# A change to a kernel

A Trainium2 kernel in raw Bass. Each change is traced through the code before it is run; then its result is given, and at the end why.

## The inputs

From the reference program:

~~~python
D_MODEL = 1024
BATCH = 1
SEQ = 512
DEPTH = 2
N_MIXERS = 2
HEAD_DIM = 64
A_Q_HEADS = 12
A_KV_HEADS = 4
A_GROUP = A_Q_HEADS // A_KV_HEADS
WINDOW = 128
BLOCK = 128
SPAN = BLOCK + 2 * WINDOW
B_HEADS = 12
GRID_W = 64
NB_ROWS_MAX = 8
NB_COLS = 16
MEM_HEADS = 4
MEM_LEN = 256
N_BUCKETS = 32
MAX_DISTANCE = 128
D_FF = -(-8 * D_MODEL // (3 * 256)) * 256
RMS_EPS = 1e-6
A_IN = (A_Q_HEADS + 2 * A_KV_HEADS + MEM_HEADS) * HEAD_DIM
B_IN = (3 * B_HEADS + MEM_HEADS) * HEAD_DIM
MIX_WIDTH = (A_Q_HEADS + MEM_HEADS) * HEAD_DIM
NEG = -1e30
DEPTH_2 = 1
CHUNK = 64
RWKV_HEAD_DIM = 64
RWKV_WIDTH = D_MODEL
RWKV_HEADS = RWKV_WIDTH // RWKV_HEAD_DIM
CONV_WIDTH = D_MODEL
CONV_KERNEL = 31
DECAY_LORA = D_MODEL // 16
A_LORA = D_MODEL // 16
V_LORA = D_MODEL // 32
G_LORA = D_MODEL // 8
D_FF_2 = -(-8 * D_MODEL // (3 * 256)) * 256
N_IN_COLS = 3 * RWKV_WIDTH + 2 * CONV_WIDTH + 2 * D_MODEL
LN_EPS = 1e-5
GN_EPS = 64e-5
_drawn_inputs = setup_inputs
def setup_inputs(seed=0):
    out = dict(first_inputs(seed))
    for name, value in second_inputs(seed + 1).items():
        if name != "x":
            out[name + "_2"] = value
    return out
def setup_inputs(seed=0):
    import zlib
    import numpy as np
    out = dict(_drawn_inputs(seed))
    spreads = {}
    factors = {'sink_a': 8.0,
     'post_ffn_norm_2': 3.04,
     'decay_w1_2': 3.373,
     'decay_w2_2': 3.676,
     'gn_w_2': 4.063,
     'gn_b_2': 48.262,
     'conv_b_2': 8.0,
     'conv_ln_b_2': 36.916,
     'conv_ln_w_2': 5.798}
    for name, (base, spread) in spreads.items():
        noise = np.random.default_rng([zlib.crc32(name.encode()), seed]).standard_normal(out[name].shape)
        drawn = base * np.exp(spread * noise) if base else spread * noise
        out[name] = __import__('jax').numpy.asarray(drawn.astype(out[name].dtype))
    for name, factor in factors.items():
        out[name] = (out[name] * factor).astype(out[name].dtype)
    return out
~~~

## The kernel

This version passes the check below. Parts that the changes do not touch are left out, as marked.

~~~python
import numpy as np
import concourse.bass as bass
from concourse import mybir
from contextlib import ExitStack
P = 128
D = 1024
KD = D // P
TOK = 512
NT = TOK // P
HD = 64
HEADS = 12
MEM = 256
# ... lines 13 to 41 left out
    half = np.arange(P) // HD
# ... lines 43 to 45 left out
    half, exact = 16, 8
# ... lines 47 to 84 left out
    def __init__(self, src, kc, scale=None, split=False, by_side=False):
        self.src, self.kc, self.scale, self.split, self.by_side = src, kc, scale, split, by_side
class Linear:
    def __init__(self, name, version, per_group):
        self.name, self.version, self.per_group = name, version, per_group
        self.panels = []
def build(nc, t, out, scratch):
# ... lines 92 to 95 left out
    with ctx:
# ... lines 97 to 100 left out
        sg = Signals()
        base = 16512
# ... lines 103 to 110 left out
        ident = take("ident", [P, P])
# ... lines 112 to 116 left out
        ones_col = take("ones_col", [P, 8])
        eps = take("eps", [P, 8])
        tok_stat = take("tok_stat", [P, 2, 8])
# ... lines 120 to 134 left out
        x_res = take("x_res", [P, KD, TOK])
# ... lines 136 to 138 left out
        w_hi = [take(f"w_hi{i}", [P, KD, P], f32r) for i in range(2)]
        w_lo = [take(f"w_lo{i}", [P, KD, P], f32r) for i in range(2)]
# ... lines 141 to 144 left out
        h_hi = take("h_hi", [P, KD, TOK], f32r)
        h_lo = take("h_lo", [P, KD, TOK], f32r)
# ... lines 147 to 166 left out
        mix_out = at("mix_out", [P, KD, TOK], big)
        mix_sq = at("mix_sq", [P, KD, TOK], big + unit)
        pre_sq = at("pre_sq", [P, KD, TOK], big + 2 * unit)
# ... lines 170 to 181 left out
        u_r, u_k, u_v, u_w, u_kk, u_b = (at(f"u_{n}", [P, KD, TOK], big + i * unit)
                                         for i, n in enumerate(("r", "k", "v", "w", "kk", "b")))
# ... lines 184 to 209 left out
        end = max(ro, ffo + 8192, so + 12288 + 3072 + 2048, big + 98304 + 768 + 2048)
        assert end <= nc.sbuf_usable_end, (end, nc.sbuf_usable_end)
        ps = ctx.enter_context(nc.psum_tensor("ps", [P, 8, 512], f32))
        def vec(name, c, i=0):
            v = (V0[name] + i) * KD + c
            return vecs[:, v:v + 1]
# ... lines 216 to 219 left out
        def linear(name, version, per_group=1):
# ... lines 221 to 268 left out
        for scaled in (0, 1):
# ... lines 270 to 285 left out
        L = {}
# ... lines 287 to 299 left out
        used, hi_done, lo_done = sg["panel_used"], sg["w_hi_ready"], sg["w_lo_ready"]
        loaded = [sg[f"raw_loaded{i}"] for i in range(4)]
        bank_free = [sg[f"bank_free{i}"] for i in range(4)]
        hh, hl = sg["h_hi_ready"], sg["h_lo_ready"]
# ... lines 304 to 369 left out
        PAIRED = ("gu0", "q1", "gu1", "lora", "rwkv_out", "gu2")
# ... lines 371 to 384 left out
        split_slot = oldest_first(lambda p: (0, 1, 2, 3) if wide(p) else (0, 1))
# ... lines 386 to 390 left out
        loaded_at, count = [], [0] * 4
# ... lines 392 to 394 left out
        def freed(eng, g):
            eng.wait_ge(bank_free[g % 4], g // 4 + 1)
# ... lines 397 to 477 left out
        vec_loads.append((vec_rows[:, 2, :], taps_rows[0:P, :]))
        vec_loads.append((vec_rows[0:TAPS * KD - P, 3, :], taps_rows[P:TAPS * KD, :]))
        FIRST_LOADS = len(set(VECS[:16]))
# ... lines 481 to 486 stand in the diff
        T_KK = KD
        T_GATE = T_KK + KD
        r0 = L["rwkv_out"].g0
# ... lines 490 to 598 left out
        def _(pool):
# ... lines 600 to 631 left out
            def attention(layer):
# ... lines 633 to 638 left out
                        w = ul[i]["w"]
                        nc.gpsimd.tensor_copy(score[:, i % SCORE_BUFFERS, w:w + 1], ul[i]["sink"]).then_inc(sg["sink_put"], 1)
# ... lines 641 to 647 stand in the diff
                    put_sink(i)
                    if i % 8 == 7 and i > 15:
# ... lines 650 to 656 stand in the diff
                    scale_raw(0, 3)
# ... lines 658 to 674 stand in the diff
            attention(1)
            add_residual("out1", mix_out)
# ... lines 677 to 683 stand in the diff
            split_lo(L["conv_in"].p0 + 4)
# ... lines 685 to 724 left out
            for c in range(1, KD):
                pool.wait_ge(sg["y_scaled"], c + 1)
                nc.gpsimd.tensor_tensor(u_r[:, c, :], u_r[:, c, :], u_v[:, c, :], ALU.add).then_inc(sg["y_bonus"], 1)
            for c in range(KD):
                if c % 2 == 0:
                    split_lo(L["rwkv_out"].p0 + c // 2 + 4)
                pool.wait_ge(sg["z_sig"], 2 * (c + 1))
                nc.gpsimd.tensor_tensor(u_b[:, c, :], u_b[:, c, :], u_w[:, c, :], ALU.mult).then_inc(sg["conv_gated"], 1)
# ... lines 733 to 739 stand in the diff
        def _(act):
            nxt = [0]
            n = {"std": 0, "sq": 0, "ffn": 0}
            own = [0]
            def link(ins):
                own[0] += 1
                ins.then_inc(sg["act_own"], 1)
                act.wait_ge(sg["act_own"], own[0])
            def split_hi(upto):
# ... lines 749 to 764 left out
            def split_hi_half(name):
# ... lines 766 to 772 left out
                nc.scalar.activation(w_hi[split_slot[p]][:, 0:4, :], raw[:, raw_slot[p], 0:4, :], ACT.Copy).then_inc(sg["w_hi_half"], 1)
            def rows_high(bank, j0, j1):
# ... lines 775 to 783 stand in the diff
                    act.wait_ge(used, last)
                    if not (name in BEFORE_NORM and i == l.groups - 1):
                        split_hi(last + 2 + more)
                    yield i, (l.g0 + i) % 4
            def copy_out(name, dst, scale=1.0):
                for i, b in groups(name):
                    nc.scalar.activation(dst(i), ps[:, b, 0:dst(i).free_size()], ACT.Copy,
                                         scale=scale).then_inc(bank_free[b], 1)
# ... lines 792 to 799 left out
            def std(which=0, blocks=NT):
                n["std"] += 1
                act.wait_ge(sg["sums_done"], n["std"])
                nc.scalar.activation(tok_stat[:, 0, 0:blocks], ps[:, 4, 0:blocks], ACT.Sqrt, scale=1.0 / D,
                                     bias=eps[:, which:which + 1]).then_inc(sg["std_ready"], 1)
# ... lines 805 to 816 left out
            def prenorm_late(version, x_count, gain, name, permuted=False):
                act.wait_ge(used, last_reader[version - 1])
                for c in range(KD):
                    act.wait_ge(sg["x_new"], x_count + c + 1)
                    x, hi = x_res[:, c, :], h_hi[:, c, :]
                    if permuted:
                        x = x.rearrange("p (r c) -> p c r", c=GRID_C)
                        hi = hi.rearrange("p (c r) -> p c r", r=GRID_R)
                    nc.scalar.activation(hi, x, ACT.Copy, scale=gain(c)).then_inc(hh, 1)
                    nc.scalar.activation(pre_sq[:, c, :], x_res[:, c, :], ACT.Square).then_inc(sg["pre_sq"], 1)
                split_hi(L[name].p0 + (5 if name in PAIRED else 3))
                std()
            def evac_squares(name, dst, sq, permuted=False):
                for i, b in groups(name):
                    src, d, q = ps[:, b, :], dst[:, i, :], sq[:, i, :]
                    if permuted:
                        src = src.rearrange("p (c r) -> p r c", r=GRID_R)
                        d, q = (v.rearrange("p (r c) -> p r c", c=GRID_C) for v in (d, q))
                    nc.scalar.activation(q, src, ACT.Square).then_inc(sg["post_sq"], 1)
                    nc.scalar.activation(d, src, ACT.Copy).then_inc(bank_free[b], 1)
# ... lines 837 to 842 stand in the diff
                    if i % 2 == 0:
                        n["ffn"] += 1
                        freed(act, L["gu" + tag].g0 + i)
                        nc.scalar.activation(silu[:, f % 2, :], silu[:, f % 2, :], ACT.Silu).then_inc(sg["silu_ready"], 1)
                        if i == 0:
                            split_hi(L["gu" + tag].p0 + 6)
                    else:
                        act.wait_ge(sg["hid_ready"], n["ffn"])
                        nc.scalar.activation(hid_hi[:, f, :], hid[:, f % 2, :], ACT.Copy).then_inc(sg["hid_hi_ready"], 1)
                evac_squares("down" + tag, h_out, h_sq)
                std()
            def attention(layer):
                b0 = NU * layer
                ul = U[layer]
                def out_of(i):
                    if not turned_by_act(i):
                        return
                    u = ul[i]
                    act.wait_ge(sg["t_done"], b0 + i + 1)
                    if i >= PT_BUFFERS:
                        act.wait_ge(sg["pv_done"], b0 + i - PT_BUFFERS + 1)
                    for dst, src in turned_parts(u, i):
                        last = nc.scalar.activation(dst, src, ACT.Copy)
                    last.then_inc(sg["pt_by_act"], 1)
# ... lines 867 to 878 stand in the diff
                sinks_put = 0
                for i, u in enumerate(ul):
                    b = i % SCORE_BUFFERS
                    total = row_sum[:, u["tile"] % 4, 2 * u["blk"] + u["e"]:2 * u["blk"] + u["e"] + 1]
                    if i % 8 == 0 and i >= 32:
                        act.wait_ge(sg["o_spread"], 8 * layer + u["tile"] - 3)
                    act.wait_ge(sg["max_done"], b0 + i + 1)
                    if u["bias"] is None:
                        nc.scalar.activation(score[:, b, 0:u["w"]], ps[:, i % 4, 0:u["w"]], ACT.Exp,
                                             bias=row_max[:, b:b + 1], accum_out=total
                                             ).then_inc(sg["exp_done"], 1)
                    else:
# ... lines 891 to 894 left out
                        nc.scalar.activation(score[:, b, 0:w], score[:, b, 0:w], ACT.Exp, scale=-1.0,
                                             bias=row_max[:, b:b + 1], accum_out=total
# ... lines 897 to 957 left out
            act.wait_ge(hl, 2 * KD)
            for c in range(KD):
                nc.scalar.activation(pre_sq[:, c, :], x_res[:, c, :], ACT.Square).then_inc(sg["pre_sq"], 1)
# ... lines 961 to 963 left out
            weights_only("k0")
# ... lines 965 to 975 stand in the diff
            weights_only("qm1")
# ... lines 977 to 983 stand in the diff
            for k in range(KD):
                r = raw[:, raw_slot[p], k, :]
# ... lines 986 to 992 stand in the diff
                if c == 6:
# ... lines 994 to 996 left out
            act.wait_ge(used, last_reader[7])
# ... lines 998 to 1016 left out
            for i, b in groups("rkv"):
                which, c = RKV_ORDER[i // KD], i % KD
                nc.scalar.activation((u_r, u_k, u_v)[which][:, c, :], ps[:, b, :], ACT.Copy,
                                     scale=omu[:, which, c:c + 1]).then_inc(sg["rkv_own_part"], 1)
            def silu_of(c):
                act.wait_ge(sg["conv_scaled"], c + 1)
                nc.scalar.activation(u_w[:, c, :], u_kk[:, c, :], ACT.Silu, scale=vec("conv_ln_w_2", c),
                                     bias=vec("conv_ln_b_2", c)).then_inc(sg["t_ready"], 1)
# ... lines 1025 to 1035 left out
            def kk_norm_of(p):
                act.wait_ge(sg["kk_sums"], p + 1)
                if p >= 2:
                    act.wait_ge(sg["kk_rec"], p - 1)
# ... lines 1040 to 1046 stand in the diff
                act.wait_ge(sg["w_sig"], KD)
                act.wait_ge(sg["rk_kept"], 1)
# ... lines 1049 to 1098 left out
            for m, (kind, i) in enumerate(products):
                for half in range(2):
# ... lines 1101 to 1121 left out
                    if kind in ("v", "bk", "triT", "lv", "u") or (kind == "tri" and half == 1):
                        act.wait_ge(sg["product_done"], 2 * m + half + 1)
                        for dst, src in parts(kind, half, i, bank):
                            ins = nc.scalar.activation(dst, src, ACT.Copy)
# ... lines 1126 to 1137 left out
            for c in range(KD):
                if c == 1:
                    split_hi(L["rwkv_out"].p0 + 4)
                if c % 2 == 0:
# ... lines 1142 to 1155 stand in the diff
                nc.scalar.activation(out_s[:, i, 0:512], ps[:, i, :], ACT.Copy).then_inc(sg["out_ready0"], 1)
        @block.vector
        def _(dve):
            n = {"rms": 0, "spread": 0, "hid": 0, "step": 0, "post": 0, "gate": 0, "pre": 0, "scaled": 0}
            own = [0]
            def link(ins):
# ... lines 1162 to 1186 stand in the diff
                    else:
                        nc.vector.tensor_tensor(lo, a, hi, ALU.subtract).then_inc(hl, 1)
            def x_low_of_chunk(gain, c):
                dve.wait_ge(sg["x_hi_ready"], c + 1)
                nc.vector.scalar_tensor_tensor(x_lo[:, c, :], x_res[:, c, :], gain(c), x_hi[:, c, :].bitcast(f32),
                                               ALU.mult, ALU.subtract).then_inc(sg["x_lo_ready"], 1)
# ... lines 1193 to 1199 stand in the diff
                    hi, lo = (v.rearrange("p (c r) -> p c r", r=GRID_R) for v in (hi, lo))
                nc.vector.scalar_tensor_tensor(lo, x, gain(c), hi, ALU.mult, ALU.subtract).then_inc(hl, 1)
            def keep_spread(permuted=False, width=TOK):
                spread()
                kept, row = spread_s[:, 0:width], ps[:, 5, 0:width]
                if permuted:
                    kept = kept.rearrange("p (c r) -> p c r", r=GRID_R)
                    row = row.rearrange("p (r c) -> p c r", c=GRID_C)
                nc.vector.tensor_copy(kept, row).then_inc(sg["r_copied"], 1)
                n["copies"] = n.get("copies", 0) + 1
                dve.wait_ge(sg["r_copied"], n["copies"])
# ... lines 1211 to 1221 left out
            def sum_pre(c):
                n["pre"] += 1
                dve.wait_ge(sg["pre_sq"], n["pre"])
                if c:
                    acc = ps[:, 6, :]
                    a = pre_sq[:, 0, :] if c == 1 else acc
                    o = pre_sq[:, 0, :] if c == KD - 1 else acc
                    ins = nc.vector.tensor_tensor(o, pre_sq[:, c, :], a, ALU.add)
                    if c < KD - 1:
                        link(ins)
                    else:
                        ins.then_inc(sg["pre_sum"], 1)
            def residual(post, late=None, permuted=False):
                if post:
                    name, src, sq, gain = post
# ... lines 1237 to 1239 left out
                for c in range(KD + 3):
                    if post and c < KD:
# ... lines 1242 to 1245 left out
                        if c == 0:
                            dve.wait_ge(sg["post_scaled"], n["scaled"])
                            if name == "out2":
                                dve.wait_ge(sg["x_in_again"], 16)
                            nc.vector.tensor_tensor(x_res[:, 0, :], x_res[:, 0, :], src[:, 0, :], ALU.add
                                                    ).then_inc(sg["x_new"], 1)
                    if 3 <= c < KD + 3 and late:
                        low_of_chunk(late[0], x_res, late[1], c - 3, permuted)
# ... lines 1254 to 1260 stand in the diff
            def ffn(post, version, gain, tag):
                prenorm_late(post, version, gain)
                l = L["gu" + tag]
                def low_of(f):
                    dve.wait_ge(sg["hid_hi_ready"], n["hid"] + f + 1)
                    nc.vector.tensor_tensor(hid_lo[:, f, :], hid[:, f % 2, :], hid_hi[:, f, :].bitcast(f32),
                                            ALU.subtract).then_inc(sg["hid_lo_ready"], 1)
# ... lines 1268 to 1297 left out
                def out_of(i):
                    if turned_by_act(i):
                        return
                    dve.wait_ge(sg["t_done"], b0 + i + 1)
                    if i >= PT_BUFFERS:
                        dve.wait_ge(sg["pv_done"], b0 + i - PT_BUFFERS + 1)
                    for dst, src in turned_parts(ul[i], i):
                        last = nc.vector.tensor_copy(dst, src)
                    last.then_inc(sg["pt_by_dve"], 1)
# ... lines 1307 to 1365 left out
                nc.vector.tensor_copy(x_res[:, c, :], ps[:, 4 + c % 4, :]).then_inc(sg["x_new"], 1)
# ... lines 1367 to 1561 left out
            for m, (kind, i) in enumerate(products):
                for half in range(2):
# ... lines 1564 to 1592 left out
                    elif kind == "bonus":
# ... lines 1594 to 1596 left out
                        if i == 1 and half == 1:
                            dve.wait_ge(sg["y_std"], 1)
                            nc.vector.reciprocal(y_rstd[:, 0:48], y_var[:, 0:48]).then_inc(sg["y_rec"], 1)
                    elif kind == "ys" and half == 1 and not no_state(kind, i, half):
                        dve.wait_ge(sg["product_done"], 2 * m + 2)
                        link(nc.vector.tensor_tensor(state[:, :, :], state[:, :, :], heads(bank, whole), ALU.add))
# ... lines 1603 to 1613 stand in the diff
            nc.vector.reciprocal(y_rstd[:, 48:64], y_var[:, 48:64]).then_inc(sg["y_rec"], 1)
            dve.wait_ge(sg["rows_hi"], 5)
            nc.vector.tensor_tensor(rows_lo[0:16, 3 * P:], ps[0:16, Y_ROW_BANK, 3 * P:], rows_hi[0:16, 3 * P:].bitcast(f32),
                                    ALU.subtract).then_inc(sg["y_rows_lo"], 1)
# ... lines 1618 to 1658 left out
        def _(pe):
            n = {"sum": 0, "hid": 0, "post": 0, "t": 0, "copies": 0, "sq": 0, "step": 0, "out": 0, "pre": 0}
            def chunk_sums(src, first, last, blocks=NT):
                for j in range(blocks):
                    ins = nc.tensor.matmul(ps[:, 4, j:j + 1], src[:, j * P:(j + 1) * P], ones_col[:, 0:1],
                                           start=(first and j == 0), stop=(last and j == blocks - 1))
                if last:
                    n["sum"] += 1
                    ins.then_inc(sg["sums_done"], 1)
# ... lines 1668 to 1675 left out
            reader = []
# ... lines 1677 to 1685 left out
            def residual(sq):
                n["step"] += KD - 2
                pe.wait_ge(sg["sum_step"], n["step"])
                chunk_sums(sq[:, 0, :], True, False)
                n["out"] += KD
                pe.wait_ge(sg["post_sq"], n["out"])
# ... lines 1692 to 1698 stand in the diff
                        pe.wait_ge(sg["x_lo_ready"], k + 1)
# ... lines 1700 to 1707 stand in the diff
                        return m_hi[:, k, :], m_lo[:, k, :]
                    return h_hi[:, k, :], h_lo[:, k, :]
                f = DOWN_SPLIT[q] + k
                if i == 0:
# ... lines 1712 to 1723 stand in the diff
                    freed(pe, l.g0 + i - 4)
                pe.wait_ge(hi_done, l.p0 + 2)
                pe.wait_ge(lo_done, l.p0 + 2)
# ... lines 1727 to 1733 stand in the diff
                        last.then_inc(sg["pair_half"], 1)
            def project(name, width=TOK, between=None, within=None, gates_read=None, begun=False):
                l = L[name]
                if name in PAIRED and not begun:
                    pair_start(name)
                    for k in range(KD):
# ... lines 1740 to 1746 stand in the diff
                    for q in range(l.per_group):
                        p = l.p0 + i * l.per_group + q
# ... lines 1749 to 1752 left out
                        else:
                            pe.wait_ge(hi_done, p + 1)
                            pe.wait_ge(lo_done, p + 1)
                        for k in range(pan.kc):
                            if within and k == 4 and i in within:
                                within[i]()
# ... lines 1759 to 1769 stand in the diff
            IDLE_BANK = 7
            def keep_clock(width, times=1):
                for _ in range(times):
                    nc.tensor.matmul(ps[:, IDLE_BANK, 0:width], ident[:, :], vecs[:, 0:width], start=True, stop=True)
            def attention(layer):
                b0 = NU * layer
                v0 = 3 if layer == 0 else 6
# ... lines 1777 to 1806 left out
                def with_values(k):
# ... lines 1808 to 1813 left out
                    for j in range(count):
                        for e in range(2):
                            off, m, v = ul[k + e]["v"][j]
                            ins = nc.tensor.matmul(
# ... lines 1818 to 1835 left out
            def pre_sums():
# ... lines 1837 to 1851 stand in the diff
            def values(name, width=TOK, between=None):
                l = L[name]
                def turn(c):
                    freed(pe, l.g0 + c)
                    if V_FIRST[name] + c == 2:
                        pe.wait_ge(sg["x_new"], KD)
                    if V_FIRST[name] + c >= 2:
                        pe.wait_ge(sg["v_placed"], V_FIRST[name] + c - 1)
                    bank = 4 + 2 * (c % 2)
                    for w, (w0, m) in enumerate(V_WINDOWS[name]):
                        last = nc.tensor.transpose(ps[0:m, bank + w // 4, (w % 4) * P:(w % 4 + 1) * P],
                                                   v_chunk[c % 2][:, w0:w0 + m], ident[:, :])
                    last.then_inc(sg["v_turned"], 1)
                project(name, width, between={**(between or {}), **{i: (lambda c=i - 1: turn(c)) for i in range(1, l.groups)}})
                turn(l.groups - 1)
# ... lines 1867 to 1911 left out
            project("k0")
            values("v0")
# ... lines 1914 to 1921 stand in the diff
            project("qm1")
# ... lines 1923 to 2167 left out
            for c in range(KD + 3):
# ... lines 2169 to 2174 left out
                if c >= 3:
# ... lines 2176 to 2187 stand in the diff
                                                   x_res[:, 4 * half + q, i * P:(i + 1) * P], ident[:, :])
# ... lines 2189 to 2220 left out
~~~

## The check

Each version is built for the chip and then run in the instruction-level simulator with its race detector on. The run must end, and the outputs must be finite and agree with the reference within bounds. A version can fail by a data race, a semaphore race, a deadlock, NaN or inf, wrong values, a read of memory that it has not written, or a refusal by the build. The simulator fills memory that was never written with NaN and refuses most reads of bytes that still belong to an earlier tile.

## Change 1, to the kernel above

~~~diff
--- before.py
+++ after.py
@@ -481,6 +481,19 @@
         tmp_flat = [at(f"tmpf{i}", [P, TOK], x_off + 2112 * i)[:, :] for i in range(10)]
         out_s = at("out_s", [P, NT, D], big)
         conv_steps = [(c, s) for c0 in range(0, KD, 2) for s in range(TAPS) for c in (c0, c0 + 1)]
+        IN_HALVES = {"out0": 4, "out2": 12}
+        JOINTS = ("out0", "down0", "out1", "down1", "out2", "down2")
+        HALF = TOK // 2
+        def cols_of(half):
+            return slice(HALF * half, HALF * half + HALF)
+        def parts_before(version):
+            return sum(2 * KD if v in IN_HALVES.values() else KD for v in range(version))
+        def added_before(name):
+            return KD + scaled_before(name)
+        def scaled_before(name):
+            return sum(2 * KD if n in IN_HALVES else KD for n in JOINTS[:JOINTS.index(name)])
+        def tails_before(name):
+            return sum(2 for n in JOINTS[:JOINTS.index(name)] if n in IN_HALVES)
         BEFORE_NORM = ("out0", "down0", "out1", "down1", "out2", "down2")
         def ahead_of_norm(name):
             return 2 if name == "down1" else 3
@@ -641,7 +654,7 @@
                 def output(tile):
                     k = tile % 2
                     pool.wait_ge(sg["o_norm"], 8 * layer + tile + 1)
-                    pool.wait_ge(hh, KD * (3 if layer == 0 else 6) + tile + 1)
+                    pool.wait_ge(hh, parts_before(3 if layer == 0 else 6) + tile + 1)
                     nc.gpsimd.tensor_tensor(h_lo[:, tile, :], o_raw[k][:, :], h_hi[:, tile, :].bitcast(f32), ALU.subtract
                                             ).then_inc(hl, 1)
                 for i in range(NU):
@@ -650,7 +663,6 @@
                         output(i // 8 - 2)
                 output(6)
                 output(7)
-            added = [0]
             def add_residual(name, src):
                 if name == "down1":
                     split_lo(L[name].p1)
@@ -658,17 +670,22 @@
                     split_lo(L[name].p1 + 1)
                     scale_raw(3, KD)
                 split_lo(L[name].p1 + ahead_of_norm(name))
-                added[0] += 1
                 for c in range(1, KD):
-                    added[0] += 1
-                    pool.wait_ge(sg["post_scaled"], added[0])
+                    pool.wait_ge(sg["post_scaled"], scaled_before(name) + c + 1)
                     nc.gpsimd.tensor_tensor(x_res[:, c, :], x_res[:, c, :], src[:, c, :], ALU.add
                                             ).then_inc(sg["x_new"], 1)
+            def add_residual_in_halves(name, src):
+                split_lo(L[name].p1 + 2)
+                for half in range(2):
+                    for c in range(0 if half else 1, KD):
+                        pool.wait_ge(sg["post_scaled"], scaled_before(name) + KD * half + c + 1)
+                        x = x_res[:, c, cols_of(half)]
+                        nc.gpsimd.tensor_tensor(x, x, src[:, c, cols_of(half)], ALU.add).then_inc(sg["x_new"], 1)
             pool.wait_ge(sg["sink_loaded"], 16)
             nc.gpsimd.tensor_scalar(sinks[:, :], sinks[:, :], -1.0, None, ALU.mult).then_inc(sg["sinks_negated"], 1)
             pool.wait_ge(sg["sinks_negated"], 1)
             attention(0)
-            add_residual("out0", mix_out)
+            add_residual_in_halves("out0", mix_out)
             split_lo(L["gu0"].p1)
             add_residual("down0", h_out)
             split_lo(L["qm1"].p1 + 3)
@@ -677,7 +694,7 @@
             split_lo(L["gu1"].p1)
             add_residual("down1", h_out)
             split_lo(lora.p1)
-            pool.wait_ge(sg["x_new"], 8 * 5)
+            pool.wait_ge(sg["x_new"], added_before("out2"))
             pool.dma_start(scratch["x"], x_res[:, :, :]).then_inc(sg["x_out"], 16)
             pool.dma_start(wa2[0:64, :], t["decay_w2_2"][0]).then_inc(sg["w2a2_loaded"], 16)
             pool.dma_start(wa2[64:128, :], t["a_2_2"][0]).then_inc(sg["w2a2_loaded"], 16)
@@ -733,7 +750,7 @@
             split_lo(L["rwkv_out"].p1)
             split_lo(L["out2"].p1)
             pool.wait_ge(sg["x_in_again"], 16)
-            add_residual("out2", u_b)
+            add_residual_in_halves("out2", u_b)
             split_lo(L["gu2"].p1)
             add_residual("down2", h_out)
         @block.scalar
@@ -775,9 +792,9 @@
                 act.wait_ge(sg["head_rows_clear"], 2)
                 nc.scalar.activation(rows_hi[0:16, j0 * P:j1 * P], ps[0:16, bank, j0 * P:j1 * P], ACT.Copy
                                      ).then_inc(sg["rows_hi"], 1)
-            def groups(name):
+            def groups(name, count=None):
                 l = L[name]
-                for i in range(l.groups):
+                for i in range(count or l.groups):
                     last = l.p0 + (i + 1) * l.per_group
                     more = 1 if wide(last + 2) and wide(l.p0) else 0
                     split_hi(last + 1 + more)
@@ -837,6 +854,56 @@
                     if i == 5:
                         nc.scalar.activation(eps[:, 7:8], eps[:, 0:1], ACT.Sqrt)
                 split_hi(L[name].p1 + ahead_of_norm(name))
+            def joint_in_halves(name, dst, sq, gain, after):
+                l = L[name]
+                for i, b in groups(name, l.groups - 2):
+                    nc.scalar.activation(sq[:, i, :], ps[:, b, :], ACT.Square).then_inc(sg["post_sq"], 1)
+                    nc.scalar.activation(dst[:, i, :], ps[:, b, :], ACT.Copy).then_inc(bank_free[b], 1)
+                nc.scalar.activation(eps[:, 7:8], eps[:, 0:1], ACT.Sqrt)
+                split_hi(l.p1 + 2)
+                def out_of(i, half):
+                    b, part = (l.g0 + i) % 4, cols_of(half)
+                    if half:
+                        act.wait_ge(used, l.p0 + i + 1)
+                    else:
+                        act.wait_ge(sg["tail_done"], tails_before(name) + i - l.groups + 3)
+                    nc.scalar.activation(sq[:, i, part], ps[:, b, part], ACT.Square).then_inc(sg["post_sq"], 1)
+                    ins = nc.scalar.activation(dst[:, i, part], ps[:, b, part], ACT.Copy)
+                    if half:
+                        ins.then_inc(bank_free[b], 1)
+                    else:
+                        ins.then_inc(sg["tail_out"], 1)
+                def std_of(half):
+                    n["std"] += 1
+                    act.wait_ge(sg["sums_done"], n["std"])
+                    nc.scalar.activation(tok_stat[:, 0, 2 * half:2 * half + 2], ps[:, 4, 2 * half:2 * half + 2], ACT.Sqrt,
+                                         scale=1.0 / D, bias=eps[:, 0:1]).then_inc(sg["std_ready"], 1)
+                def high_of(c, half):
+                    act.wait_ge(sg["x_new"], added_before(name) + KD * half + c + 1)
+                    nc.scalar.activation(h_hi[:, c, cols_of(half)], x_res[:, c, cols_of(half)], ACT.Copy,
+                                         scale=gain(c)).then_inc(hh, 1)
+                def square_of(c, part):
+                    nc.scalar.activation(pre_sq[:, c, part], x_res[:, c, part], ACT.Square).then_inc(sg["pre_sq"], 1)
+                out_of(l.groups - 2, 0)
+                out_of(l.groups - 1, 0)
+                std_of(0)
+                for c in range(KD):
+                    high_of(c, 0)
+                    if c == 0:
+                        out_of(l.groups - 2, 1)
+                    if c == 3:
+                        out_of(l.groups - 1, 1)
+                    if c == 5:
+                        std_of(1)
+                    if c >= 4:
+                        square_of(c - 4, cols_of(0))
+                for c in range(KD):
+                    high_of(c, 1)
+                    if c == 3:
+                        split_hi(L[after].p0 + 3)
+                    square_of(c, cols_of(1) if c < 4 else slice(0, TOK))
+                split_hi(L[after].p0 + 5)
+                std()
             def ffn(tag):
                 for i, b in groups("gu" + tag):
                     f = i // 2
@@ -867,12 +934,12 @@
                 def raw_out(tile):
                     act.wait_ge(sg["pv_done"], b0 + 8 * tile + 8)
                     if tile >= 2:
-                        act.wait_ge(hl, KD * v0 + tile - 1)
+                        act.wait_ge(hl, parts_before(v0) + tile - 1)
                     nc.scalar.activation(o_raw[tile % 2][:, :], ps[:, 6 + tile % 2, :], ACT.Copy).then_inc(sg["o_raw"], 1)
                 def output(tile):
                     act.wait_ge(sg["o_norm"], 8 * layer + tile + 1)
                     if tile == 7:
-                        act.wait_ge(hl, KD * v0 + 7)
+                        act.wait_ge(hl, parts_before(v0) + 7)
                     nc.scalar.activation(h_hi[:, tile, :], o_raw[tile % 2][:, :], ACT.Copy).then_inc(hh, 1)
                 v0 = 3 if layer == 0 else 6
                 act.wait_ge(used, last_reader[2 if layer == 0 else 5])
@@ -965,11 +1032,9 @@
             values("v0")
             weights_only("qm0")
             attention(0)
-            evac_squares("out0", mix_out, mix_sq)
-            std()
-            prenorm_late(4, 8, lambda c: vec("norm_ffn_pre", c, 0), "gu0")
+            joint_in_halves("out0", mix_out, mix_sq, lambda c: vec("norm_ffn_pre", c, 0), "gu0")
             ffn("0")
-            prenorm_late(5, 16, lambda c: vec("norm_mix_pre", c, 1), "q1", permuted=True)
+            prenorm_late(5, added_before("down0"), lambda c: vec("norm_mix_pre", c, 1), "q1", permuted=True)
             weights_only("q1")
             weights_only("k1")
             values("v1")
@@ -977,7 +1042,7 @@
             attention(1)
             evac_squares("out1", mix_out, mix_sq, permuted=True)
             std()
-            prenorm_late(7, 24, lambda c: vec("norm_ffn_pre", c, 1), "gu1")
+            prenorm_late(7, added_before("out1"), lambda c: vec("norm_ffn_pre", c, 1), "gu1")
             ffn("1")
             p = lora.p0 + 3
             act.wait_ge(loaded[raw_slot[p]], loaded_at[p])
@@ -986,7 +1051,7 @@
                 last = nc.scalar.activation(r, r, ACT.Copy, scale=vec("mu_wag_2", k, 2))
             last.then_inc(sg["raw_scaled_g"], 1)
             for c in range(KD):
-                act.wait_ge(sg["x_new"], 32 + c + 1)
+                act.wait_ge(sg["x_new"], added_before("down1") + c + 1)
                 nc.scalar.activation(x_hi[:, c, :], x_res[:, c, :], ACT.Copy, scale=vec("pre_mix_norm_2", c)
                                      ).then_inc(sg["x_hi_ready"], 1)
                 nc.scalar.activation(pre_sq[:, c, :], x_res[:, c, :], ACT.Square).then_inc(sg["pre_sq"], 1)
@@ -1040,7 +1105,7 @@
                 nc.scalar.activation(head_stat[:, p % 2, 0, :], ps[:, 4, 0:16], ACT.Sqrt).then_inc(sg["kk_norm"], 1)
             def w_of(c):
                 act.wait_ge(sg["pre_w"], c + 1)
-                act.wait_ge(hl, KD * 9 + c + 1)
+                act.wait_ge(hl, parts_before(9) + c + 1)
                 nc.scalar.activation(u_w[:, c, :], ps[:, 4 + c % 3, :], ACT.Sigmoid,
                                      bias=vec("decay_w0_2", c)).then_inc(sg["w_sig"], 1)
             def decay_of(c):
@@ -1142,14 +1207,12 @@
                     act.wait_ge(sg[f"merge_in{c // 2}"], 16 * 6)
                 for gate in (u_kk, u_w):
                     nc.scalar.activation(gate[:, c, :], gate[:, c, :], ACT.Sigmoid).then_inc(sg["z_sig"], 1)
-            act.wait_ge(hl, KD * 11)
+            act.wait_ge(hl, parts_before(11))
             for c, b in groups("rwkv_out"):
                 act.wait_ge(sg["t_ready"], n["t"] + c + 1)
                 nc.scalar.activation(m_hi[:, c, :], u_kk[:, c, :], ACT.Copy).then_inc(hh, 1)
             n["t"] += KD
-            evac_squares("out2", u_b, u_k)
-            std()
-            prenorm_late(12, 40, lambda c: vec("pre_ffn_norm_2", c), "gu2")
+            joint_in_halves("out2", u_b, u_k, lambda c: vec("pre_ffn_norm_2", c), "gu2")
             ffn("2")
             for i in range(NT):
                 act.wait_ge(sg["out_t"], i + 1)
@@ -1162,25 +1225,25 @@
                 own[0] += 1
                 ins.then_inc(sg["dve_own"], 1)
                 dve.wait_ge(sg["dve_own"], own[0])
-            def rstd(blocks=NT):
+            def rstd(blocks=NT, first=0):
                 n["rms"] += 1
                 dve.wait_ge(sg["std_ready"], n["rms"])
-                nc.vector.reciprocal(tok_stat[:, 1, 0:blocks], tok_stat[:, 0, 0:blocks]).then_inc(sg["row_ready"], 1)
+                nc.vector.reciprocal(tok_stat[:, 1, first:blocks], tok_stat[:, 0, first:blocks]).then_inc(sg["row_ready"], 1)
             def spread():
                 n["spread"] += 1
                 dve.wait_ge(sg["spread_done"], n["spread"])
-            def sum_squares(sq):
-                for c in range(KD - 1):
+            def sum_squares(sq, count=KD - 1):
+                for c in range(count):
                     n["post"] += 1
                     dve.wait_ge(sg["post_sq"], n["post"])
                     if c:
                         dve.wait_ge(sg["sum_step"], n["step"])
                         nc.vector.tensor_tensor(sq[:, 0, :], sq[:, 0, :], sq[:, c, :], ALU.add).then_inc(sg["sum_step"], 1)
                         n["step"] += 1
-                n["post"] += 1
+                n["post"] += 1 if count == KD - 1 else 4
             def low(version, src, gain=None, width=TOK):
                 for c in range(KD):
-                    dve.wait_ge(hh, KD * version + c + 1)
+                    dve.wait_ge(hh, parts_before(version) + c + 1)
                     a, hi, lo = src[:, c, 0:width], h_hi[:, c, 0:width].bitcast(f32), h_lo[:, c, 0:width]
                     if gain:
                         nc.vector.scalar_tensor_tensor(lo, a, gain(c), hi, ALU.mult, ALU.subtract).then_inc(hl, 1)
@@ -1193,7 +1256,7 @@
             def low_of_chunk(version, src, gain, c, permuted=False):
                 if version == "x":
                     return x_low_of_chunk(gain, c)
-                dve.wait_ge(hh, KD * version + c + 1)
+                dve.wait_ge(hh, parts_before(version) + c + 1)
                 x, hi, lo = src[:, c, :], h_hi[:, c, :].bitcast(f32), h_lo[:, c, :]
                 if permuted:
                     x = x.rearrange("p (r c) -> p c r", c=GRID_C)
@@ -1254,7 +1317,54 @@
                 if late:
                     for c in range(KD):
                         sum_pre(c)
+            def joint_in_halves(post, version, late_gain):
+                name, src, sq, gain = post
+                l, base = L[name], scaled_before(post[0])
+                sum_squares(sq, KD - 2)
+                rstd(2)
+                spread()
+                def scale(c, half):
+                    part = cols_of(half)
+                    if not half and c >= KD - 2:
+                        dve.wait_ge(sg["tail_out"], tails_before(name) + c - KD + 3)
+                    else:
+                        freed(dve, l.g0 + c)
+                    nc.vector.scalar_tensor_tensor(src[:, c, part], src[:, c, part], gain(c), ps[:, (5, 7)[half], part],
+                                                   ALU.mult, ALU.mult).then_inc(sg["post_scaled"], 1)
+                def low_of(c, half):
+                    part = cols_of(half)
+                    dve.wait_ge(hh, parts_before(version) + KD * half + c + 1)
+                    nc.vector.scalar_tensor_tensor(h_lo[:, c, part], x_res[:, c, part], late_gain(c),
+                                                   h_hi[:, c, part].bitcast(f32), ALU.mult, ALU.subtract).then_inc(hl, 1)
+                for c in range(KD + 2):
+                    if c < KD:
+                        scale(c, 0)
+                    if c == 0:
+                        dve.wait_ge(sg["post_scaled"], base + 1)
+                        if name == "out2":
+                            dve.wait_ge(sg["x_in_again"], 16)
+                        x = x_res[:, 0, cols_of(0)]
+                        nc.vector.tensor_tensor(x, x, src[:, 0, cols_of(0)], ALU.add).then_inc(sg["x_new"], 1)
+                    if c >= 2:
+                        low_of(c - 2, 0)
+                    if c == 6:
+                        rstd(NT, 2)
+                spread()
+                for c in range(KD + 2):
+                    if c < KD:
+                        scale(c, 1)
+                    if c >= 2:
+                        low_of(c - 2, 1)
+                n["scaled"] += 2 * KD
+                n["pre"] += 4
+                for c in range(KD):
+                    sum_pre(c)
             def prenorm_late(post, version, gain, permuted=False):
+                if post[0] in IN_HALVES:
+                    joint_in_halves(post, version, gain)
+                    rstd()
+                    keep_spread()
+                    return
                 residual(post, (version, gain), permuted)
                 rstd()
                 keep_spread(permuted)
@@ -1603,11 +1713,11 @@
                         nc.vector.tensor_tensor(state[:, :, :], state[:, :, :], decay_end[:, :, i:i + 1].broadcast_to([P, KD, HD]),
                                                 ALU.mult).then_inc(bank_out[bank], 1)
             def low_of_y(c):
-                dve.wait_ge(hh, KD * 10 + c + 1)
+                dve.wait_ge(hh, parts_before(10) + c + 1)
                 nc.vector.tensor_tensor(h_lo[:, c, :], u_r[:, c, :], h_hi[:, c, :].bitcast(f32), ALU.subtract
                                         ).then_inc(hl, 1)
             def low_of_merged(c):
-                dve.wait_ge(hh, KD * 11 + c + 1)
+                dve.wait_ge(hh, parts_before(11) + c + 1)
                 nc.vector.tensor_tensor(m_lo[:, c, :], u_kk[:, c, :], m_hi[:, c, :].bitcast(f32), ALU.subtract
                                         ).then_inc(hl, 1)
             dve.wait_ge(sg["y_std"], 2)
@@ -1692,7 +1802,7 @@
                 chunk_sums(sq[:, KD - 1, :], False, True)
                 n["post"] += KD
                 token_spread("post_scaled", n["post"])
-            def operand(name, l, k, i, q):
+            def operand(name, l, k, i, q, half=0):
                 if name == "lora":
                     if i == 0:
                         pe.wait_ge(sg["x_hi_ready"], k + 1)
@@ -1700,8 +1810,8 @@
                     return x_hi[:, k, :], x_lo[:, k, :]
                 if l.version is not None:
                     if i == 0:
-                        pe.wait_ge(hh, KD * l.version + k + 1)
-                        pe.wait_ge(hl, KD * l.version + k + 1)
+                        pe.wait_ge(hh, parts_before(l.version) + KD * half + k + 1)
+                        pe.wait_ge(hl, parts_before(l.version) + KD * half + k + 1)
                     if name in ("mk0", "mv0", "mk1", "mv1"):
                         return mem_hi[int(name[2])][:, k, :], mem_lo[int(name[2])][:, k, :]
                     if name == "out2":
@@ -1712,12 +1822,12 @@
                     pe.wait_ge(sg["hid_hi_ready"], n["hid"] + f + 1)
                     pe.wait_ge(sg["hid_lo_ready"], n["hid"] + f + 1)
                 return hid_hi[:, f, :], hid_lo[:, f, :]
-            def three(g, p, k, a, width, first, end):
+            def three(g, p, k, a, part, first, end):
                 ah, al = a
-                wh, wl, bank = w_hi[split_slot[p]], w_lo[split_slot[p]], ps[:, g % 4, 0:width]
-                nc.tensor.matmul(bank, wh[:, k, :], ah[:, 0:width], start=first, stop=False)
-                nc.tensor.matmul(bank, wl[:, k, :], ah[:, 0:width], start=False, stop=False)
-                return nc.tensor.matmul(bank, wh[:, k, :], al[:, 0:width], start=False, stop=end)
+                wh, wl, bank = w_hi[split_slot[p]], w_lo[split_slot[p]], ps[:, g % 4, part]
+                nc.tensor.matmul(bank, wh[:, k, :], ah[:, part], start=first, stop=False)
+                nc.tensor.matmul(bank, wl[:, k, :], ah[:, part], start=False, stop=False)
+                return nc.tensor.matmul(bank, wh[:, k, :], al[:, part], start=False, stop=end)
             def pair_start(name):
                 l = L[name]
                 for i in range(2):
@@ -1727,7 +1837,7 @@
             def pair_chunk(name, k):
                 l = L[name]
                 for i in range(2):
-                    last = three(l.g0 + i, l.p0 + i, k, operand(name, l, k, i, 0), TOK, k == 0, k == KD - 1)
+                    last = three(l.g0 + i, l.p0 + i, k, operand(name, l, k, i, 0), slice(0, TOK), k == 0, k == KD - 1)
                     if k == KD - 1:
                         last.then_inc(used, 1)
                     if k == 3 and i == 0 and name in HALF_SPLIT:
@@ -1740,7 +1850,7 @@
                         pair_chunk(name, k)
                 if gates_read:
                     pe.wait_ge(*gates_read)
-                for i in range(2 if name in PAIRED else 0, l.groups):
+                for i in range(2 if name in PAIRED else 0, l.groups - 2 if name in IN_HALVES else l.groups):
                     g = l.g0 + i
                     if g >= 4:
                         freed(pe, g - 4)
@@ -1759,11 +1869,64 @@
                             if p in in_halves and k == 4:
                                 pe.wait_ge(hi_done, p + 1)
                                 pe.wait_ge(lo_done, p + 1)
-                            last = three(g, p, k, operand(name, l, k, i, q), width, q == 0 and k == 0,
+                            last = three(g, p, k, operand(name, l, k, i, q), slice(0, width), q == 0 and k == 0,
                                          q == l.per_group - 1 and k == pan.kc - 1)
                         last.then_inc(used, 1)
                     if between and i in between:
                         between[i]()
+            def joint_in_halves(name, sq, after):
+                l, a = L[name], L[after]
+                tail = (l.groups - 2, l.groups - 1)
+                n["step"] += KD - 3
+                def sums(half):
+                    for c in tail:
+                        pe.wait_ge(sg["post_sq"], n["out"] + KD - 1 + 2 * half + c - tail[0])
+                        for j in (2 * half, 2 * half + 1):
+                            last = nc.tensor.matmul(ps[:, 4, j:j + 1], sq[:, c, j * P:(j + 1) * P], ones_col[:, 0:1],
+                                                    start=False, stop=(c == tail[1]))
+                    n["sum"] += 1
+                    last.then_inc(sg["sums_done"], 1)
+                def spread(half):
+                    pe.wait_ge(sg["row_ready"], n["sum"])
+                    if not half and reader:
+                        pe.wait_ge(*reader.pop())
+                    for j in (2 * half, 2 * half + 1):
+                        last = nc.tensor.matmul(ps[:, (5, 7)[half], j * P:(j + 1) * P],
+                                                tok_stat[:, 1, j:j + 1].broadcast_to([P, P]), ident[:, :],
+                                                start=True, stop=True)
+                    last.then_inc(sg["spread_done"], 1)
+                for half in range(2):
+                    for i in tail:
+                        p = l.p0 + i
+                        if not half:
+                            freed(pe, l.g0 + i - 4)
+                            pe.wait_ge(hi_done, p + 1)
+                            pe.wait_ge(lo_done, p + 1)
+                        for k in range(KD):
+                            if not half and i == tail[0] and k == 5:
+                                pe.wait_ge(sg["sum_step"], n["step"])
+                                chunk_sums(sq[:, 0, :], True, False)
+                            if half and i == tail[0] and k == 3:
+                                sums(0)
+                            if half and i == tail[1] and k == 1:
+                                spread(0)
+                            last = three(l.g0 + i, p, k, operand(name, l, k, i, 0), cols_of(half), k == 0, k == KD - 1)
+                        last.then_inc(used if half else sg["tail_done"], 1)
+                pair_start(after)
+                for half in range(2):
+                    for k in range(KD):
+                        for i in range(2):
+                            last = three(a.g0 + i, a.p0 + i, k, operand(after, a, k, i, 0, half), cols_of(half),
+                                         k == 0, k == KD - 1)
+                            if half and k == KD - 1:
+                                last.then_inc(used, 1)
+                        if not half and k == 1:
+                            sums(1)
+                        if not half and k == 4:
+                            spread(1)
+                n["out"] += KD + 2
+                n["post"] += 2 * KD
+                reader.append((sg["post_scaled"], n["post"]))
             def all_freed(name):
                 for g in range(L[name].g0 + L[name].groups - 4, L[name].g0 + L[name].groups):
                     freed(pe, g)
@@ -1837,15 +2000,15 @@
                 n["pre"] += 1
                 pe.wait_ge(sg["pre_sum"], n["pre"])
                 chunk_sums(pre_sq[:, 0, :], True, True)
-            def project_late(name):
+            def project_late(name, begun=False):
                 n["copies"] += 1
                 late = lambda: token_spread("r_copied", n["copies"])
                 if name in PAIRED:
-                    project(name, between={2: pre_sums}, within={3: late})
+                    project(name, between={2: pre_sums}, within={3: late}, begun=begun)
                 else:
                     project(name, between={1: pre_sums, 2: late})
-            def ffn(tag):
-                project_late("gu" + tag)
+            def ffn(tag, begun=False):
+                project_late("gu" + tag, begun)
                 project("down" + tag)
                 n["hid"] += KF
                 residual(h_sq)
@@ -1914,8 +2077,8 @@
             project("qm0")
             attention(0)
             project("out0")
-            residual(mix_sq)
-            ffn("0")
+            joint_in_halves("out0", mix_sq, "gu0")
+            ffn("0", begun=True)
             project_late("q1")
             project("k1")
             values("v1")
@@ -2176,12 +2339,12 @@
                     pair_chunk("rwkv_out", c - 3)
             project("rwkv_out", gates_read=(sg["t_ready"], T_GATE + KD), begun=True)
             project("out2")
-            residual(u_k)
-            ffn("2")
+            joint_in_halves("out2", u_k, "gu2")
+            ffn("2", begun=True)
             all_freed("down2")
-            pe.wait_ge(sg["post_scaled"], 6 * KD)
+            pe.wait_ge(sg["post_scaled"], scaled_before("down2") + KD)
             for half in range(2):
-                pe.wait_ge(sg["x_new"], 6 * KD + 4 * half + 4)
+                pe.wait_ge(sg["x_new"], added_before("down2") + 4 * half + 4)
                 for i in range(NT):
                     for q in range(4):
                         last = nc.tensor.transpose(ps[:, NT * half + i, q * P:(q + 1) * P],
~~~

### Trace

1. Hunks in order.
- Helpers: `IN_HALVES`, `JOINTS`, `HALF` = 256, four count functions.
- Pool: `hh` wait via `parts_before`; `added` removed; new `add_residual_in_halves` (`post_scaled`, `x_new`, `x_res` halves) for out0 and out2; `x_new` wait before the spill.
- Act: `groups` gains `count`; new `joint_in_halves` (banks 0-3, bank 4, `tail_done`, `tail_out`, `post_sq`, `hh`, `pre_sq`); constants replaced.
- Dve: `rstd(first)`, `sum_squares(count)`, new `joint_in_halves` (banks 5, 7), branch in `prenorm_late`.
- Pe: `operand(half)`, `three(part)`, `project` stops two groups early, new `joint_in_halves`, `begun` passed on, final waits.

2. Counts. `scaled_before`: out0 0, down0 16, out1 24, down1 32, out2 40, down2 56. `added_before` adds 8: 8, 24, 32, 40, 48, 64. The old constants 8, 16, 24, 32, 40 each gain 8 after out0, and `8 * 5` becomes 48. The last waits are `post_scaled` 64 and `x_new` 68, 72. The totals are 2·16 + 4·8 = 64 and 72. `parts_before(3)` = 24, `(6)` = 56, `(12)` = 104, since version 4 gives 16 increments. These agree.

3. `post_sq` and `sum_step`. Act increments six whole chunks, then (6, half 0), (7, half 0), (6, half 1), (7, half 1): 10. Dve counts 6 + 4, Pe `KD + 2`. `sums(0)` waits for out+7 and out+8, `sums(1)` for out+9 and out+10. Dve adds for c = 1..5, five steps, and Pe counts `KD - 3` = 5. `tail_done` waits are `tails_before` + 1 and + 2, with two increments per joint. All match.

4. Does `first` on half 1 destroy half 0 in the tail banks? `start=True` clears bits over the whole bank but not data, as the Trainium skill, "PSUM — Partial Sum Buffer", states. Pe finishes all eight k of half 0 of a group before half 1 begins in that bank, and the two groups use different banks. The same holds in the `after` loop. In bank 4 only the `j == 0` matmul of `chunk_sums` starts; columns 1-3 overwrite on cleared bits, and the later `sums` accumulate. Values survive.

5. Are the tail banks kept to one engine at a time? With b6 = (g0+6)%4 and b7 = (g0+7)%4, Pe issues: (half 0, group 6) into b6 columns 0:256, increment `tail_done`; (half 0, group 7) into b7, increment `tail_done`; then (half 1, group 6) into b6 columns 256:512.
- Act `out_of(6, 0)` waits `tail_done` ≥ 1, then reads `ps[:, b6, 0:256]` twice: the Square increments `post_sq`, the Copy increments `tail_out`.
- For `half` = 1 the `if not half:` waits are skipped, and `operand` waits only when `i == 0`, while i is 6. So k = 0, 1, 2 of (half 1, group 6) are issued with no wait on Act.
- The first wait is in `sums(0)` at k = 3, on `post_sq`. Pe never waits on `tail_out`; only Dve does.
- Nothing therefore orders Act's reads of b6 against nine Pe matmuls into b6 on all 128 partitions. The bytes are disjoint, but the same skill page states that two engines on one bank and quadrant collide even on disjoint columns, and that guarding goes by bank.
- In practice Act has the 24 matmuls of group 7 as slack, which is timing and not an order. This is an unordered same-bank pair.

6. Bank b7. Pe starts (half 1, group 7) after `sums(0)` waited for out+8, the Square of `out_of(7, 0)`. The Copy that follows on Act increments `tail_out`, which Pe does not wait for. Between lie only the 15 matmuls of k = 3..7 of group 6. At k = 1 `spread(0)` waits for `row_ready`, which follows `std_of(0)`, issued on Act after that Copy. The k = 0 matmuls into b7 precede that wait and remain unordered against the Copy.

7. Bank 4. `std_of(0)` reads columns 0:2 after `sums_done`. `sums(1)` writes columns 2:4 later in Pe's stream than `spread(0)`, whose `row_ready` wait follows `rstd(2)` and so `std_ready`. Ordered. `std_of(1)` precedes `spread(1)` the same way, and `pre_sums` comes later still.

8. Banks 5 and 7. `spread(0)` writes bank 5 columns 0:256 after popping `reader`; Dve reads after `spread_done`. `spread(1)` writes bank 7 columns 256:512, a separate bank from the one `scale(c, 0)` reads. Earlier readers of bank 7 include `raw_out(7)`, which precedes `output(7)` and its `hh` increment; `project("out0")` waits for `hh` at i = 0. Bank 7's users ahead of out2 are left out. The next bank 5 write pops `post_scaled` at `n["post"]`, 16, assuming `token_spread` pops `reader`; its body is left out.

9. Semaphores with two producers. `x_new`: Dve gives the first increment (chunk 0, half 0). Pool's first add waits for `post_scaled` ≥ base+2, from `scale(1, 0)`, issued after Dve's add, the same shape as in `residual`. The other 15 come from Pool in order, so `high_of(c, half)` at added+8·half+c+1 names the right add: Pool's half 1 starts at c = 0, increment 9. `hl`: Dve gives 16 in half-major order, matching `operand`.

10. SBUF overwrites. `high_of(c, 0)` writes `h_hi[:, c, 0:256]` while Pe may still run half 1, reading `ah[:, 256:512]`: disjoint bytes. Half 0 reads were complete at `tail_done` 2. `high_of(c, 1)` follows `out_of(7, 1)`, which waits `used` ≥ p0+8. `sq[:, 0, :]` is read by Pe after `sum_step`. `pre_sq`: four early increments (chunks 0-3, half 0), then eight; Dve skips 4 and `sum_pre(c)` waits 4+c+1. Every column of all eight chunks is written.

11. Deadlock. `pair_start(after)` waits for `freed(g0+4)`, `freed(g0+5)` of the old linear, released in Act's first loop, and `hi_done` ≥ p1+2, given by `split_hi(l.p1 + 2)` early; the body of `split_hi` is left out. `sums(1)` needs `out_of(7, 1)` at c = 3, after `high_of(3, 0)`, which needs `scale(3, 0)` and only `spread(0)`. `spread(1)` at k = 4 needs `rstd(NT, 2)` at Dve c = 6. By then `low_of(4, 0)` is issued. `std_of(1)` follows `high_of(5, 0)`, needing `scale(5, 0)`. Pe's k ≤ 4 need `hl` up to 5. No cycle appears.

12. Weighing. Counts, accumulation bits and wait chains close. What stays open is steps 5 and 6: Pe writes half 1 of b6 and b7 while Act's Copy reads of half 0 of the same banks have no semaphore that Pe waits for before the first of those writes. The missing order exists on every schedule and is met first at the out0 joint. A pass would need the check to judge by bytes or by actual overlap alone. The forecast is a PSUM bank conflict reported as a data race.

Verdict before the run: it fails with a data race (chance of passing: 35 in 100).

### Result

The version failed with a data race.

~~~text
PsumBankConflict: PSUM bank conflict (core 0): PE WRITE(ps) and the earlier Activation READ(ps) both use PSUM bank 2, partitions 0-31, and nothing orders them: the earlier instruction is Activation instruction #208 and engine PE is only synchronized with Activation instructions through #203.
Prior Instruction I-2967 : ACT Activation out=[dt.float32@mix_out_97_set+3072:[[4096, 128], [1, 256]]] in=[dt.float32@ps_set+1024:[[4096, 128], [1, 256]], 0, 1, 0] func=ActivationFunctionType.Copy  update:S[tail_out]++1
Current Instruction I-10779 :  PE Matmult out=[dt.float32@ps_set+1280:[[4096, 128], [1, 256]]] in=[dt.float32r@h_hi_78_set+256:[[4096, 128], [1, 256]], dt.float32r@w_hi2_74_set:[[1024, 128], [1, 128]]] start_tensor_calc=True stop_tensor_calc=False tile_size=(128, 128) tile_position=(0, 0) 
~~~

## Trying a fix

Step 5 found this fault. The `tail_out` Copy, #208, reads `ps_set+1024`, bank 2; the Matmult with `start_tensor_calc=True` writes `ps_set+1280`, the same bank. PE knows Activation only through #203. PE must wait on `tail_out` before half 1 of each tail group, which also mends step 6.

~~~diff
--- before.py
+++ after.py
@@ -1899,4 +1899,6 @@
                     for i in tail:
                         p = l.p0 + i
+                        if half:
+                            pe.wait_ge(sg["tail_out"], tails_before(name) + i - tail[0] + 1)
                         if not half:
                             freed(pe, l.g0 + i - 4)
~~~

Half 1 of groups 6 and 7 now waits for `tails_before(name)` + 1 and + 2, counts that Act reaches after only `tail_done`, so no cycle forms. Each Copy follows its Square on Act, so both reads are covered. The counts are 1, 2 at out0 and 3, 4 at out2. The remaining risk is a fault hidden behind the first, above all at out2, where slot reuse and the earlier users of banks 5 and 7 rest on left-out lines. A pass is more likely than not. Chance of passing: 73 in 100.

The patched version stopped with an error in the simulator.

~~~text
RuntimeError: I-10794: start=False matmul into ps outside an open accumulation group in that PSUM bank (none started, already stopped, or the data belongs to another group): missing start=True?
~~~

### A second try, on top of the first

The bank conflict is gone and a fault it hid now shows. The message is a `start=False` matmul into `ps` with no open group in its bank. The likely place of I-10794 is `sums(0)`, 15 instructions after the former I-10779. With the new wait counted, nine matmuls, a wait, two matmuls and a wait lead to chunk 7: `j` = 0, then `j` = 1. There `stop=(c == tail[1])` closes bank 4's group at `j` = 0, so `j` = 1 falls outside it. `sums(1)` has the same slip, as `sums(0)` has already stopped the group. Each half needs its own group: start at its first column of chunk 0, stop at its last column of chunk 7. Moving the stop to the very end would leave the group open while `std_of(0)` reads it.

~~~diff
--- before.py
+++ after.py
@@ -1880,9 +1880,11 @@
                 n["step"] += KD - 3
                 def sums(half):
-                    for c in tail:
-                        pe.wait_ge(sg["post_sq"], n["out"] + KD - 1 + 2 * half + c - tail[0])
+                    for c in (0,) + tail:
+                        if c:
+                            pe.wait_ge(sg["post_sq"], n["out"] + KD - 1 + 2 * half + c - tail[0])
                         for j in (2 * half, 2 * half + 1):
                             last = nc.tensor.matmul(ps[:, 4, j:j + 1], sq[:, c, j * P:(j + 1) * P], ones_col[:, 0:1],
-                                                    start=False, stop=(c == tail[1]))
+                                                    start=(c == 0 and j == 2 * half),
+                                                    stop=(c == tail[1] and j == 2 * half + 1))
                     n["sum"] += 1
                     last.then_inc(sg["sums_done"], 1)
@@ -1908,5 +1910,4 @@
                             if not half and i == tail[0] and k == 5:
                                 pe.wait_ge(sg["sum_step"], n["step"])
-                                chunk_sums(sq[:, 0, :], True, False)
                             if half and i == tail[0] and k == 3:
                                 sums(0)
~~~

Each half is now one closed group over chunks 0, 6 and 7, where chunk 0 holds the sum of chunks 0 to 5, so every column still gets all eight. The second start clears bits but no data, and comes after `spread(0)`, whose `row_ready` follows the read by `std_of(0)`. `sq[:, 0, :]` is read later than before, yet no later than chunk 7. No count changes. The risk left is another hidden fault, chiefly at out2; a pass is likelier than not. Chance of passing: 74 in 100.

The patched version passed the check.

The run confirms both patches together, in the simulator only, as the patched version was not run on a chip. The wait cures the bank conflict. The regrouped sums give up chunk 0's early place at k = 5 but keep both halves. Placing I-10794 assumed that waits are numbered. "counts that Act reaches after only `tail_done`" is false: Act's stream first passes six groups and `split_hi(l.p1 + 2)`.

## Why change 1 failed

Two engines that touch one PSUM bank on the same partitions need an order, disjoint columns included: the first message applies this, and the Trainium skill, "PSUM — Partial Sum Buffer", states it. Before the change Pe wrote each group at full width, Act read it after `used`, and Pe came back to the bank only through `freed`, which waits for `bank_free`.

A chip is exposed too. By that page, an overlap raises `PSUM_COLLISION` and can give the reader wrong data. Only the 24 matmuls of half 0 of group 7 separate the pair, and whether the two overlap on a chip was not tested.

The second fault has another rule, which its message gives: a `start=False` matmul should fall inside a group that is open in its bank, since the simulator can refuse one that does not. `chunk_sums` keeps it with `stop=(last and j == blocks - 1)`, so the flag falls on the last column alone; the new `sums` tested the chunk and not the column. By the same page a stop flag has no observable effect on hardware, so this was a refusal by the simulator and not shown to be wrong values on a chip. The second patch adds the same chunks into each column as before, so for the chip's sums it only quiets the check; the wait of the first patch is what removes the hazard on a chip.

The trace in hindsight. Step 5 decided the first fault: it named the skipped waits and the absence of a Pe wait on `tail_out`. One count in step 6 is short: after the wait for out+8, the two `sums(0)` matmuls for `tail[1]` are issued too, so 17 matmuls lie between, not 15; its conclusion stands. The failing run did not reach that second pair, and in the patched version the wait for `tails_before(name)` + 2 orders it.

Step 4 followed the start flags in bank 4 and the chip's bits, where its account holds, but did not test the stop flags of `sums`. Step 12's "Counts, accumulation bits and wait chains close" therefore missed the second fault.

Steps 8 and 11 rested on left-out lines (`token_spread`, bank 7's earlier users, `split_hi`). The patched version's run met no conflict or deadlock there. Step 12's doubt is settled: for two engines in one PSUM bank on the same partitions, the check judges by bank and by order, not by bytes.

To carry over. When a change splits a PSUM bank into column halves so that TensorE writes one half after another engine is released to read the other, check that TensorE's first matmul there is ordered after the last read of that bank on the same partitions, by a wait on that read's semaphore or by a chain of waits that implies it; disjoint columns give no protection. Where an accumulation is split too, follow the stop flags as well as the start flags, matmul by matmul in each bank, since the simulator can refuse a `start=False` matmul outside an open group, as it did here.
